# A change to a kernel

A Trainium2 kernel in Tile for eight cores. Each change is traced through the code before it is run; then its result is given, and at the end why.

## The inputs

From the reference program:

~~~python
D_MODEL = 1024
BATCH = 1
SEQ = 2048
DEPTH = 1
GRID_W = 64
CTX_LEN = 256
MIX_W = D_MODEL
HEAD_DIM = 64
GDN_W = MIX_W // 2
HGRN_W = MIX_W - GDN_W
GDN_HEADS = GDN_W // HEAD_DIM
HGRN_HEADS = HGRN_W // HEAD_DIM
CONV_W = 3
CHUNK = 64
D_FF = 4 * D_MODEL
N_MOD = 6
EPS = 1e-6
LB_FLOOR = 1e-30
IN_SIZES = (3 * GDN_W, GDN_W, 4 * GDN_HEADS, HGRN_W, HGRN_W, HGRN_W, HGRN_W, HGRN_W)
N_IN = 4 * GDN_W + 4 * GDN_HEADS + 5 * HGRN_W
kernel_name = 'hybrid_gdn_hgrn2_prefix_dit'
_drawn_inputs = setup_float32
def setup_float32(seed: int = 0) -> dict:
    key = jax.random.key(0)
    ks = jax.random.split(key, 20)
    nrm = lambda k, shape, s: jax.random.normal(k, shape, jnp.float32) * s
    x = nrm(ks[0], (BATCH, SEQ, D_MODEL), 1.0)
    c = nrm(ks[1], (BATCH, D_MODEL), 1.0)
    ctx = nrm(ks[2], (BATCH, CTX_LEN, D_MODEL), 1.0)
    c_ctx = nrm(ks[3], (D_MODEL,), 1.0)
    w_mod = nrm(ks[4], (DEPTH, D_MODEL, N_MOD * D_MODEL), D_MODEL ** -0.5)
    b_mod = nrm(ks[5], (DEPTH, N_MOD * D_MODEL), 0.02)
    norm1_g = 1.0 + nrm(ks[6], (DEPTH, D_MODEL), 0.05)
    norm2_g = 1.0 + nrm(ks[7], (DEPTH, D_MODEL), 0.05)
    w_in = nrm(ks[8], (DEPTH, D_MODEL, N_IN), D_MODEL ** -0.5)
    conv_w = nrm(ks[9], (DEPTH, CONV_W, 3 * GDN_W), CONV_W ** -0.5)
    a_log = jnp.log(jax.random.uniform(ks[10], (DEPTH, 2, GDN_HEADS), jnp.float32, 1.0, 16.0))
    dt_bias = jnp.log(jnp.expm1(jax.random.uniform(ks[11], (DEPTH, 2, GDN_HEADS), jnp.float32, 1e-3, 1e-1)))
    gdn_norm_g = 1.0 + nrm(ks[12], (DEPTH, HEAD_DIM), 0.05)
    hgrn_norm_g = 1.0 + nrm(ks[13], (DEPTH, HEAD_DIM), 0.05)
    lb_logits = nrm(ks[14], (DEPTH, 2, HGRN_W), 0.5)
    w_out = nrm(ks[15], (DEPTH, MIX_W, D_MODEL), MIX_W ** -0.5)
    w_mlp1 = nrm(ks[16], (DEPTH, D_MODEL, D_FF), D_MODEL ** -0.5)
    w_mlp2 = nrm(ks[17], (DEPTH, D_FF, D_MODEL), D_FF ** -0.5)
    final_g = 1.0 + nrm(ks[18], (D_MODEL,), 0.05)
    return {'x': x, 'c': c, 'ctx': ctx, 'c_ctx': c_ctx, 'w_mod': w_mod, 'b_mod': b_mod,
            'norm1_g': norm1_g, 'norm2_g': norm2_g, 'w_in': w_in, 'conv_w': conv_w,
            'a_log': a_log, 'dt_bias': dt_bias, 'gdn_norm_g': gdn_norm_g, 'hgrn_norm_g': hgrn_norm_g,
            'lb_logits': lb_logits, 'w_out': w_out, 'w_mlp1': w_mlp1, 'w_mlp2': w_mlp2, 'final_g': final_g}
def setup_float32(seed=0):
    import zlib
    import numpy as np
    out = dict(_drawn_inputs(seed))
    spreads = {}
    factors = {'ctx': 6.992, 'c_ctx': 5.646, 'gdn_norm_g': 3.738, 'hgrn_norm_g': 4.815}
    for name, (base, spread) in spreads.items():
        noise = np.random.default_rng([zlib.crc32(name.encode()), seed]).standard_normal(out[name].shape)
        drawn = base * np.exp(spread * noise) if base else spread * noise
        out[name] = __import__('jax').numpy.asarray(drawn.astype(out[name].dtype))
    for name, factor in factors.items():
        out[name] = (out[name] * factor).astype(out[name].dtype)
    return out
def setup_inputs():
    return {k: jnp.asarray(v).astype(jnp.bfloat16) for k, v in setup_float32(0).items()}
~~~

## The kernel

This version passes the check below. Parts that the changes do not touch are left out, as marked.

~~~python
import numpy as np
import ml_dtypes
import concourse.bass as bass
from concourse import mybir
from concourse.libnrt import PhysicalAddress, get_dma_mask_from_physical, logical_to_physical_core_id
from concourse.kernels.custom_comms.operand import DstId, remote_transfer
F32 = mybir.dt.float32
BF = mybir.dt.bfloat16
U16 = mybir.dt.uint16
AF = mybir.ActivationFunctionType
OP = mybir.AluOpType
PS = bass.MemoryType.PSUM
EPS = 1e-6
ALLG = [list(range(8))]
NCH = 36
C_ID, C_LST, C_INC, C_ALL, C_INCL, C_NEG, C_STR, C_LV, C_HM, C_DIAG, C_DUP, C_ONE = (
    0, 128, 256, 384, 512, 576, 640, 704, 1088, 1472, 1536, 1664)
C_TOT = 1792
def input_shard_spec():
    ax = ("core_a", "core_b", "hbm")
    return {
        "x": (None, ax, None),
        "ctx": (None, ax, None),
    }
# ... lines 25 to 46 left out
        same = (j // (2 * b)) == (i // (2 * b))
# ... lines 48 to 69 left out
def kernel(tc, ins, outs):
    nc = tc.nc
    out = outs[0]
    V, S, T, G = nc.vector, nc.scalar, nc.tensor, nc.gpsimd
# ... lines 74 to 76 left out
    SW = 4616
    def mm(o, lhsT, rhs, start=True, stop=True):
        return T.matmul(o, lhsT=lhsT, rhs=rhs, start=start, stop=stop, skip_group_check=True)
    def bc(ap, shape):
        return ap.to_broadcast(shape)
    pid = nc.sync.partition_id()
    from contextlib import ExitStack
    es = ExitStack()
    with es:
        cp = es.enter_context(tc.tile_pool(name="cst", bufs=1))
        sp = es.enter_context(tc.tile_pool(name="slots", bufs=1))
        pjp = es.enter_context(tc.tile_pool(name="pj", bufs=3, space=PS))
        pgp = es.enter_context(tc.tile_pool(name="pg", bufs=4, space=PS))
        chp = es.enter_context(tc.tile_pool(name="ch", bufs=1, space=PS))
        pring = chp.tile([128, 8, 64], F32, name="pring")
        def ps(name="ps"):
            return pgp.tile([128, 512], F32, name=name, tag="ps")
        def pj(name="pj"):
            return pjp.tile([128, 512], F32, name=name, tag="pj")
        def slot(i, name):
            return sp.tile([128, SW], BF, name=name, tag=f"s{i}")
        def fview(t):
            return t[:, 0:4608].bitcast(F32)
        xp = es.enter_context(ExitStack())
        P1 = tc.tile_pool(name="p1", bufs=1)
        cst = cp.tile([128, C_TOT], BF, name="cst")
        G.dma_start(out=cst[:, 128:], in_=c_dram[:, 128:])
        ident = cst[:, C_ID:C_ID + 128]
        LST = cst[:, C_LST:C_LST + 128]
        ALLB = cst[:, C_ALL:C_ALL + 128]
        vecs = cp.tile([38, 128], BF, name="vecs")
        modA = cp.tile([128, 8, 4], F32, name="modA")
        modB = cp.tile([128, 8, 4], F32, name="modB")
        moA = cp.tile([128, 4], F32, name="moA")
        moB = cp.tile([128, 4], F32, name="moB")
        mA = modA[:].rearrange("p r t -> p (r t)").rearrange("p (m k s) -> p m k s", m=2, k=8)
        mB = modB[:].rearrange("p r t -> p (r t)").rearrange("p (m k) -> p m k", m=4)
        vcol = cp.tile([128, 38], F32, name="vcol")
        sc = cp.tile([128, 8, 2], BF, name="sc")
        s1 = cp.tile([128, 8, 2], F32, name="s1")
        sh1 = cp.tile([128, 8, 2], BF, name="sh1")
        s2 = cp.tile([128, 8], F32, name="s2")
        cb = cp.tile([128, 10], F32, name="cb")
        ncb = cp.tile([128, 10], F32, name="ncb")
        gn = cp.tile([128, 1], BF, name="gn")
        gnf = cp.tile([128, 1], F32, name="gnf")
        al = cp.tile([128, 2], BF, name="al")
        lnq = cp.tile([128, 1], F32, name="lnq")
        epsc = cp.tile([128, 1], F32, name="epsc")
        mhalf = cp.tile([128, 1], F32, name="mhalf")
        cw = cp.tile([3, 192], BF, name="cw")
        cwc = cp.tile([128, 6], F32, name="cwc")
        diag = cp.tile([128, 3, 128], BF, name="diag")
        diagv = cp.tile([64, 3, 64], BF, name="diagv")
        selt = cp.tile([128, 4], F32, name="selt")
        mf = cp.tile([128, 3, 128], F32, name="mf")
        small = cp.tile([128, 16], F32, name="small")
        V.memset(epsc[:], EPS)
        zero = cp.tile([128, 1], BF, name="zero")
# ... lines 136 to 140 left out
        xTa = p1.tile([128, 8, 1024], BF, name="xTa")
        xTb = p1.tile([128, 8, 1280], BF, name="xTb")
        wl = p1.tile([128, 8, 608], BF, name="wl")
        wc = p1.tile([128, 8, 608], BF, name="wc")
        P0 = tc.tile_pool(name="p0", bufs=1)
        p0 = P0.__enter__()
        win = p0.tile([128, 8, 608], BF, name="win")
        wm = p0.tile([128, 8, 256], BF, name="wm")
        xs = p0.tile([128, 3, 1024], BF, name="xs")
        xTo = [p0.tile([128, 8, n], BF, name=f"xTo{n}") for n in (128, 160)]
        xn = p0.tile([128, 3, 1024], BF, name="xn")
# ... lines 152 to 165 left out
        WOFF = (512, 0, 1024, 1536, 2592, 3104, 3616, 2080, 4128)
        def load_win(*js):
            for j in js:
                sy.dma_start(out=win[:, :, j * 64:j * 64 + 64], in_=wv[:, :, bass.ds(pid * 64 + WOFF[j], 64)])
# ... lines 170 to 181 left out
        ET = mybir.EngineType
        MS = tc.manual_schedule(engines={ET.Activation, ET.PE, ET.DVE})
        MS.__enter__()
        S.preload_act_table_set("natural_log_exp_and_others")
        def norm_a(t):
            n = 128 if t < 2 else 32
            junk = p0.tile([128, 1024], BF, name="junk")
            S.activation(junk[0:n, :], xs[0:n, t, :], AF.Square, accum_out=small[0:n, t:t + 1])
            V.tensor_scalar(small[0:n, 4 + t:5 + t], small[0:n, t:t + 1], 1.0 / 1024, EPS, op0=OP.mult, op1=OP.add)
            G.tensor_tensor(small[0:n, 8 + t:9 + t], small[0:n, 4 + t:5 + t], mhalf[0:n, :], op=OP.pow)
        def norm_b(t):
            n = 128 if t < 2 else 32
            V.tensor_scalar(xn[0:n, t, :], xs[0:n, t, :], small[0:n, 8 + t:9 + t], None, op0=OP.mult)
        def norm_c(t):
            n = 128 if t < 2 else 32
            pt = pgp.tile([128, 8, 128], BF, name="pt", tag="ps")
            for k in range(8):
                T.transpose(pt[:, k, 0:n], xn[0:n, t, k * 128:k * 128 + 128], ident[0:n, 0:n])
            dst = xTo[0][:] if t == 0 else (xTo[1][:, :, 0:128] if t == 1 else xTo[1][:, :, 128:160])
            V.tensor_copy(dst, pt[:, :, 0:n])
        pv = pj()
        mm(pv[:, 0:38], vecs[:, :], ident[0:38, 0:38])
        V.tensor_copy(vcol[:], pv[:, 0:38])
        norm_a(0)
        cc_ = cp.tile([128, 16], F32, name="cc_")
# ... lines 207 to 215 left out
        norm_a(1)
        pm = pj()
        for t in range(2):
            for k in range(8):
# ... lines 220 to 247 left out
        UN = S5[:, 0:4608].rearrange("p (n t) -> p n t", t=128)
        ch = lambda ap: ap.rearrange("p (n t) -> p n t", t=64)
        kd, CT = ch(S6[:, 0:2304]), ch(S6[:, 2304:4608])
        QKT, PT = ch(S7[:, 0:2048]), ch(S7[:, 2048:4096])
# ... lines 252 to 257 left out
        def tpos(g):
            return 0 if g == 4 else 256 + 512 * g
        def proj_ctx(ti, al_=pj):
            m = 128 if ti < 4 else 96
            p = al_("pjc")
            for k in range(8):
                mm(p[0:m, 0:256], wc[:, k, ti * 128:ti * 128 + m], xg[1][:, :, k, 128:160], k == 0, k == 7)
            return p
        def proj_row(ti, u, i, al_=pj):
            m = 128 if ti < 4 else 96
            p = al_("pjr")
            for k in range(8):
                mm(p[0:m, :], wl[:, k, ti * 128:ti * 128 + m], xg[u][:, 4 * i:4 * i + 4, k, 0:128], k == 0, k == 7)
            return p
        def proj_col(ti, g):
            p = pj("pjq")
            pv_ = p[:].rearrange("p (c r u a) -> p c r u a", c=16, u=2, a=2)
            for u in range(2):
                for k in range(8):
                    rhs = xg[u][:, :, k, 0:128].rearrange("p r (a c) -> p c r a", c=64)[:, 16 * g:16 * g + 16]
                    mm(pv_[:, :, :, u, :], wl[:, k, ti * 128:ti * 128 + 128], rhs, k == 0, k == 7)
            return p
        def rowdst(ap, u, i):
            return ap.rearrange("p (r u t) -> p r u t", u=2, t=128)[:, 4 * i:4 * i + 4, u, :]
        def rt(ap):
            return ap.rearrange("p (r t) -> p r t", t=128)
        ROW = ((0, 0), (0, 1), (1, 0), (1, 1))
        GR = (4, 0, 1, 2, 3)
        def fold(c0, c1):
            for k in range(8):
                V.tensor_scalar(wl[:, k, c0:c1], win[:, k, c0:c1], s1[:, k, 0:1], None, op0=OP.mult)
        def fold_c(c0, c1):
            for k in range(8):
                S.activation(wc[:, k, c0:c1], win[:, k, c0:c1], AF.Copy, scale=s1[:, k, 1:2])
        def bias(ti):
            m = 128 if ti < 4 else 96
            pb = pj("pb")
            for k in range(8):
                mm(pb[0:m, 0:2], win[:, k, ti * 128:ti * 128 + m], sh1[:, k, :], k == 0, k == 7)
            V.tensor_copy(cb[0:m, 2 * ti:2 * ti + 2], pb[0:m, 0:2])
        def p_gate(u, i):
            p = proj_row(4, u, i, ps)
            hi = rowdst(abh[64:96, 256:2304], u, i)
            V.tensor_scalar(hi, rt(p[64:96, :]), cb[64:96, 8:9], None, op0=OP.add)
            V.scalar_tensor_tensor(rowdst(abl[64:96, 256:2304], u, i), rt(p[64:96, :]), cb[64:96, 8:9], hi,
                                   op0=OP.add, op1=OP.subtract)
            S.activation(rowdst(gate[0:64, :], u, i), rt(p[0:64, :]), AF.Identity, bias=cb[0:64, 8:9])
        def p_kq(u, i):
            p = proj_row(0, u, i, ps)
            V.tensor_scalar(rowdst(zkq_l[:, 1:2049], u, i), rt(p[:]), cb[:, 0:1], None, op0=OP.add)
        def p_val(u, i):
            p = proj_row(1, u, i)
            V.tensor_scalar(rowdst(zv_l[:, 1:2049], u, i), rt(p[0:64, :]), cb[0:64, 2:3], None, op0=OP.add)
            V.tensor_scalar(rowdst(gate[64:128, :], u, i), rt(p[64:128, :]), cb[64:128, 2:3], None, op0=OP.add)
# ... lines 312 to 322 left out
        fold_c(0, 128)
        pcw = pj("pcw")
        mm(pcw[:, 0:3], cw[:, 0:128], ident[0:3, 0:3])
        mm(pcw[0:64, 3:6], cw[:, 128:192], ident[0:3, 0:3])
# ... lines 327 to 335 left out
        alf = cp.tile([128, 2], F32, name="alf")
        V.tensor_copy(alf[:], al[:])
        selb = cp.tile([128, 4], BF, name="selb")
# ... lines 339 to 343 left out
        BATCH = ((0, 4), (4, 12), (28, 36), (12, 20), (20, 28))
        def c3(ap, nb):
            return ap.rearrange("p (n t) -> p n t", n=nb)
        def fl(ap):
            return ap.rearrange("p n t -> p (n t)")
        p_gate(1, 0)
        p_gate(1, 1)
        p = proj_ctx(4, ps)
        V.tensor_scalar(abh[64:96, 0:256], p[64:96, 0:256], cb[64:96, 9:10], None, op0=OP.add)
        V.scalar_tensor_tensor(abl[64:96, 0:256], p[64:96, 0:256], cb[64:96, 9:10], abh[64:96, 0:256],
                               op0=OP.add, op1=OP.subtract)
        pg = ps()
        pgv = pg[:, 0:72].rearrange("p (n a) -> p n a", a=4)
        for m in range(NCH // 2):
            mm(pgv[:, m, :], abh[64:96, m * 128:m * 128 + 128], selb[64:96, :], True, False)
            mm(pgv[:, m, :], abl[64:96, m * 128:m * 128 + 128], selb[64:96, :], False, True)
        g2 = cp.tile([128, 2, NCH], F32, name="g2")
        g2t = cp.tile([128, 2, NCH], F32, name="g2t")
        logg = cp.tile([128, NCH], F32, name="logg")
        beta = cp.tile([128, NCH], F32, name="beta")
        e3 = cp.tile([128, 3, NCH], F32, name="e3")
        neg = cp.tile([128, NCH], F32, name="neg")
        gst = cp.tile([128, NCH], F32, name="gst")
# ... lines 367 to 380 left out
        for c0, c1 in BATCH:
# ... lines 382 to 385 left out
        S.activation(beta[:], g2[:, 1, :], AF.Exp, scale=-1.0)
        p3 = ps()
        for a in range(3):
            mm(p3[:, a * NCH:a * NCH + NCH], mf[:, a, :], logg[:])
        S.activation(e3[:], p3[:, 0:3 * NCH].rearrange("p (a n) -> p a n", a=3), AF.Exp)
        V.tensor_scalar(neg[:], e3[:, 0, :], -1.0, None, op0=OP.mult)
        e3b = cp.tile([128, NCH], F32, name="e3b")
        V.tensor_tensor(e3b[:], e3[:, 1, :], beta[:], op=OP.mult)
        def steporder(dst, src):
            V.tensor_copy(dst[0:64, :], src[0:64, :])
            V.tensor_copy(dst[64:128, 0:4], src[64:128, 0:4][:, ::-1])
            V.tensor_copy(dst[64:128, 4:NCH], src[64:128, 4:NCH][:, ::-1])
        steporder(gst, e3[:, 2, :])
        p = proj_ctx(0, ps)
        V.tensor_scalar(zkq_c[:, 1:257], p[:, 0:256], cb[:, 1:2], None, op0=OP.add)
        for c0, c1 in BATCH:
            nb = c1 - c0
            w = nb * 64
            Gt = Gta[:, c0 * 64:c1 * 64]
            p = ps("dd")
            mm(p[:, 0:w], LST, Gt[:, 0:w], True, False)
            mm(p[:, 0:w], ident, bc(cst[:, C_NEG:C_NEG + 64].unsqueeze(1), [128, nb, 64]), False, True)
            S.activation(fl(dec[:, c0:c1, :]), p[:, 0:w], AF.Exp)
            if c0:
                pe = ps("eg")
                mm(pe[:, 0:w], ALLB, Gt[:, 0:w])
                S.activation(fl(EG[:, c0 - 4:c1 - 4, :]), pe[:, 0:w], AF.Exp)
        sqs = {}
        for g in GR:
            z, o, n = (zkq_c, 0, 256) if g == 4 else (zkq_l, 512 * g, 512)
            p = ps("cv")
            for a in range(3):
                mm(p[:, 0:n], diag[:, a, :], z[:, o + a:o + a + n], a == 0, a == 2)
# ... lines 419 to 429 left out
        for g in GR:
            n = 256 if g == 4 else 512
            p = ps("nr")
            mm(p[:, 0:n], ALLB, sqs[g][:, 0:n])
            rsf[g] = fview(S6)[:, tpos(g):tpos(g) + 512]
# ... lines 435 to 444 left out
        TP = tc.tile_pool(name="tmp", bufs=2, side="right")
        tp = TP.__enter__()
        for g in GR:
            n = 256 if g == 4 else 512
            sl = slice(tpos(g), tpos(g) + n)
            rs = tp.tile([128, 512], BF, name="rs")
# ... lines 451 to 454 left out
        F = fview(slot(0, "F"))
        LAG = 9
        def p_thread():
            for g in GR:
# ... lines 459 to 462 left out
                if g < 4:
                    gs = slice(g * 512, g * 512 + 512)
                    S.activation(q2[0:64, gs], p[64:128, :], AF.Silu, bias=cb[64:128, b:b + 1])
                    G.tensor_copy(q2[64:128, gs], q2[0:64, gs])
                yield
            for g in GR:
                p, n = (proj_ctx(2), 256) if g == 4 else (proj_col(2, g), 512)
# ... lines 470 to 473 left out
                V.tensor_scalar(F[:, sl], F[:, sl], 1e-30, None, op0=OP.add)
                yield
            for sl in (slice(0, 1024), slice(1024, 2048)):
                S.activation(gate[0:64, sl], gate[0:64, sl], AF.Sigmoid)
                yield
        pt_ = p_thread()
        for _ in range(3):
            next(pt_)
        MS.__exit__(None, None, None)
        MS = tc.manual_schedule(engines={ET.Activation})
        MS.__enter__()
        for g in GR:
            z, o, n = (zv_c, 0, 256) if g == 4 else (zv_l, 512 * g, 512)
            p = pj("cv")
            for a in range(3):
                mm(p[0:64, 0:n], diagv[:, a, :], z[:, o + a:o + a + n], a == 0, a == 2)
            S.activation(vh[0:64, tpos(g):tpos(g) + n], p[0:64, 0:n], AF.Silu)
        S.activation(gate[64:128, :], gate[64:128, :], AF.Silu)
        def eo(ap, b, t_):
            return ap.rearrange("p (a t b) -> p a t b", t=2, b=b)[:, :, t_, :]
        def gdn_batch(c0, c1, act=False):
# ... lines 495 to 500 left out
            Bm = tp.tile([128, 512], BF, name="Bm", bufs=3)
            G.tensor_tensor(dec[:, c0:c1, :], dec[:, c0:c1, :], col(beta[:, c0:c1]), op=OP.mult)
            V.tensor_tensor(c3(Bm[:, 0:w], nb), dec[:, c0:c1, :], bcc(cst[:, C_STR:C_STR + 64]), op=OP.mult)
            pk = ps("kk")
            for n in range(nb):
                for h in halves:
                    mm(pk[h, sn[n]], kqn[:, c0 + n, 0:64], kqn[:, c0 + n, 0:64])
            N = tp.tile([128, 512], BF, name="N", bufs=5)
            V.tensor_tensor(N[:, 0:w], pk[:, 0:w], Bm[:, 0:w], op=OP.mult)
            def level_mask(l, eng):
                Nl = tp.tile([128, 512], BF, name="Nl", bufs=6)
                eng.tensor_tensor(c3(Nl[:, 0:w], nb), c3(N[:, 0:w], nb),
                                  bcc(cst[:, C_LV + 64 * l:C_LV + 64 * l + 64]), op=OP.mult)
                return Nl
            N0 = level_mask(0, V)
            yield
            At = tp.tile([128, 512], BF, name="At", bufs=5)
            Bt = tp.tile([128, 512], BF, name="Bt", bufs=5)
            pa = ps("ia")
            dg = bcc(cst[:, C_DIAG:C_DIAG + 64])
            V.tensor_tensor(c3(Bt[0:64, 0:w], nb), c3(N0[0:64, 0:w], nb), dg[0:64], op=OP.add)
            V.tensor_tensor(c3(At[64:128, 0:w], nb), c3(N0[64:128, 0:w], nb), dg[64:128], op=OP.add)
            mm(pa[:, 0:w], ident, dg, True, False)
            for n in range(nb):
                e = n == nb - 1
                mm(pa[0:64, sn[n]], N0[0:64, sn[n]], i64, False, e)
                mm(pa[64:128, sn[n]], N0[64:128, sn[n]], j64, False, e)
            Nl = level_mask(1, V)
            S.activation(At[0:64, 0:w], pa[0:64, 0:w], AF.Copy)
            S.activation(Bt[64:128, 0:w], pa[64:128, 0:w], AF.Copy)
            yield
            for l in range(1, 6):
                b = 1 << l
                py = ps("iy")
                for n in range(nb):
                    mm(py[0:64, sn[n]], Nl[0:64, sn[n]], At[0:64, sn[n]])
                    mm(py[64:128, sn[n]], Nl[64:128, sn[n]], Bt[64:128, sn[n]])
                Yt = tp.tile([128, 512], BF, name="Yt", bufs=5)
                S.activation(Yt[:, 0:w], py[:, 0:w], AF.Copy)
                if l < 5:
                    Nl = level_mask(l + 1, V if l == 1 else G)
                yield
                pab = ps("iab")
                ha = slice(0, 128) if l < 5 else slice(64, 128)
                hb_ = slice(0, 128) if l < 5 else slice(0, 64)
                if act:
                    mm(pab[:], ident, bc(zero[:], [128, 512]), True, False)
                    mm(pab[ha, 0:w // 2], ident[ha, ha], eo(At[ha, 0:w], b, 0), False, False)
                    mm(pab[hb_, 256:256 + w // 2], ident[hb_, hb_], eo(Bt[hb_, 0:w], b, 1), False, False)
                for n in range(nb):
                    s_ = sn[n]
                    c_ = slice(n * 32, n * 32 + 32)
                    d_ = slice(256 + n * 32, 256 + n * 32 + 32)
                    st = not act
                    if l < 5:
                        mm(pab[0:64, c_], Bt[0:64, s_], eo(Yt[0:64, s_], b, 0), st)
                    mm(pab[64:128, c_], Yt[64:128, s_], eo(At[64:128, s_], b, 0), st)
                    mm(pab[0:64, d_], Yt[0:64, s_], eo(Bt[0:64, s_], b, 1), st)
                    if l < 5:
                        mm(pab[64:128, d_], At[64:128, s_], eo(Yt[64:128, s_], b, 1), st)
                Ae, Bo = eo(At[ha, 0:w], b, 0), eo(Bt[hb_, 0:w], b, 1)
                pA = pab[ha, 0:w // 2].rearrange("p (a b) -> p a b", b=b)
                pB = pab[hb_, 256:256 + w // 2].rearrange("p (a b) -> p a b", b=b)
                if act:
                    S.activation(Ae, pA, AF.Copy)
                    S.activation(Bo, pB, AF.Copy)
                else:
                    V.tensor_tensor(Ae, Ae, pA, op=OP.add)
                    V.tensor_tensor(Bo, Bo, pB, op=OP.add)
                if l == 2 and lat:
                    pq = ps("kq")
                    for n in range(nb):
                        for h in halves:
                            mm(pq[h, sn[n]], kqn[:, c0 + n, 0:64], kqn[:, c0 + n, 64:128])
                    V.tensor_tensor(fl(QKT[:, c0 - 4:c1 - 4, :]), pq[:, 0:w], fl(dec[:, c0:c1, :]), op=OP.mult)
                if l == 3 and lat:
                    pd = ps("qd")
                    mm(pd[:, 0:w], cst[0:64, C_DUP:C_DUP + 128], kqn[:, c0:c1, 64:128])
                    V.tensor_tensor(fl(PT[:, c0 - 4:c1 - 4, :]), pd[:, 0:w], fl(EG[:, c0 - 4:c1 - 4, :]), op=OP.mult)
                if l == 1:
                    pkt = ps("kt")
                    for n in range(nb):
                        for h in halves:
                            mm(pkt[h, sn[n]], kqn[:, c0 + n, 0:64], i64)
                    kT = tp.tile([128, 512], BF, name="kT", bufs=5)
                    S.activation(kT[:, 0:w], pkt[:, 0:w], AF.Copy)
                    G.tensor_tensor(UN[:, c0:c1, 64:128], c3(kT[:, 0:w], nb), col(neg[:, c0:c1]), op=OP.mult)
                    G.tensor_tensor(kd[:, c0:c1, :], c3(kT[:, 0:w], nb), col(e3b[:, c0:c1]), op=OP.mult)
                yield
            pvt = ps("vt")
            for n in range(nb):
                for h in halves:
                    mm(pvt[h, sn[n]], vh[0:64, (c0 + n) * 64:(c0 + n) * 64 + 64], i64)
            S.activation(UN[:, c0:c1, 0:64], c3(pvt[:, 0:w], nb), AF.Copy)
            yield
            for q_ in range(0, nb, 4):
                pu = ps("uw")
                for n in range(q_, q_ + 4):
                    o_ = slice((n - q_) * 128, (n - q_) * 128 + 128)
                    mm(pu[0:64, o_], Bt[0:64, sn[n]], UN[0:64, c0 + n, :])
                    mm(pu[64:128, o_], At[64:128, sn[n]], UN[64:128, c0 + n, :])
                S.activation(UN[:, c0 + q_:c0 + q_ + 4, :], pu[:].rearrange("p (n t) -> p n t", t=128), AF.Copy)
            yield
            pct = ps("ct")
            for n in range(nb):
                for h in halves:
                    mm(pct[h, sn[n]], UN[h, c0 + n, 64:128], kd[h, c0 + n, :])
            S.activation(fl(CT[:, c0:c1, :]), pct[:, 0:w], AF.Copy)
            if lat:
                yield
                ppt = ps("pt")
                mm(ppt[:, 0:w], ident, fl(PT[:, c0 - 4:c1 - 4, :]), True, False)
                for n in range(nb):
                    for h in halves:
                        mm(ppt[h, sn[n]], UN[h, c0 + n, 64:128], QKT[h, c0 + n - 4, :], False, n == nb - 1)
                S.activation(fl(PT[:, c0 - 4:c1 - 4, :]), ppt[:, 0:w], AF.Copy)
        fwd = list(range(NCH))
        bwd = [3, 2, 1, 0] + list(range(35, 3, -1))
        V.memset(SG[:, 0, :], 0.0)
        def gstep(t):
            pc = pring[:, t % 8, :]
            for h, n in ((halves[0], fwd[t]), (halves[1], bwd[t])):
                mm(pc[h, :], kd[h, n, :], UN[h, n, 0:64], True, False)
                mm(pc[h, :], CT[h, n, :], SG[h, t, :], False, True)
            V.scalar_tensor_tensor(SG[:, t + 1, :], SG[:, t, :], gst[:, t:t + 1], pc[:], op0=OP.mult, op1=OP.add)
        H = {}
        def h_thread():
            H["pool"] = tc.tile_pool(name="hp", bufs=1)
            H["hp"] = hp = H["pool"].__enter__()
            X = hp.tile([128, NCH, 64], BF, name="X")
            Y = hp.tile([128, NCH, 64], BF, name="Y")
            A = hp.tile([128, 16, 64], BF, name="A")
            kst = hp.tile([128, NCH, 64], BF, name="kst")
            hvT = hp.tile([128, NCH, 64], BF, name="hvT")
            tots = [F] + [hp.tile([128, 1152 >> l], F32, name=f"tot{l}")[:] for l in range(6)]
            Kc, Fc, qc = ch(Ks), ch(F), ch(q2)
            def hgrn_half(c0, c1):
                L0 = max(c0, 4)
                npair = (c1 - L0) // 2
                m0 = (L0 - 4) // 2
                if c0 == 0:
                    V.memset(X[0:64, 0:4, :], 0.0)
                    V.memset(Y[64:128, 0:4, :], 0.0)
                V.tensor_tensor(X[0:64, L0:c1, :], qc[0:64, L0 - 4:c1 - 4], Fc[0:64, L0:c1], op=OP.mult)
                G.tensor_tensor(Y[64:128, L0:c1, :], qc[64:128, L0 - 4:c1 - 4], Fc[64:128, L0:c1], op=OP.mult)
                V.tensor_copy(X[64:128, c0:c1], Kc[64:128, c0:c1])
                V.tensor_copy(Y[0:64, c0:c1], Kc[0:64, c0:c1])
                p = pj("dg")
                for m in range(npair):
                    for par in range(2):
                        n = L0 + 2 * m + par
                        mm(p[par * 64:par * 64 + 64, m * 64:m * 64 + 64], Kc[:, n, :], qc[:, n - 4, :])
                V.tensor_tensor(A[:, m0:m0 + npair, :], p[:, 0:npair * 64].rearrange("p (m t) -> p m t", t=64),
                                bc(cst[:, C_DIAG:C_DIAG + 64].unsqueeze(1), [128, npair, 64]), op=OP.mult)
                yield
                for l in range(6):
                    b = 1 << l
                    p, pq_ = pj("hf"), pj("hb")
                    for n in range(L0, c1):
                        m, par = (n - L0) // 2, (n - L0) % 2
                        h = halves[par]
                        Xo = eo(X[0:64, n, :], b, 1)
                        Ye = eo(Y[64:128, n, :], b, 0)
                        mm(p[h, m * 32:m * 32 + 32], Y[0:64, n, :], Xo)
                        mm(pq_[h, m * 32:m * 32 + 32], X[64:128, n, :], Ye)
                    tv = tots[l][:, (c0 * 64) >> l:(c1 * 64) >> l].rearrange("p (a t) -> p a t", t=2)
                    nb = (c1 - c0) * 64 // (2 * b)
                    Xo = eo(fl(X[:, c0:c1, :]), b, 1)
                    V.tensor_tensor(Xo, Xo, bc(tv[:, :, 0:1], [128, nb, b]), op=OP.mult)
                    Ye = eo(fl(Y[:, c0:c1, :]), b, 0)
                    G.tensor_tensor(Ye, Ye, bc(tv[:, :, 1:2], [128, nb, b]), op=OP.mult)
                    yield
                    V.tensor_tensor(tots[l + 1][:, (c0 * 64) >> (l + 1):(c1 * 64) >> (l + 1)], tv[:, :, 0], tv[:, :, 1],
                                    op=OP.mult)
                    o = C_HM + 64 * l
                    for t_, p_, oo in ((1, p, o), (0, pq_, o + 32)):
                        msk = cst[:, oo:oo + 32].bitcast(U16).unsqueeze(1)
                        V.copy_predicated(eo(fl(A[:, m0:m0 + npair, :]), b, t_), bc(msk, [128, npair, 32]),
                                          p_[:, 0:npair * 32].rearrange("p (m c) -> p m c", c=32))
            def hgrn_kv(c0, c1):
                pk = pj("tk")
                w = (c1 - c0) * 64
                for n in range(c0, c1):
                    s_ = slice((n - c0) * 64, (n - c0) * 64 + 64)
                    mm(pk[0:64, s_], Y[0:64, n, :], i64)
                    mm(pk[64:128, s_], X[64:128, n, :], j64)
                S.activation(fl(kst[:, c0:c1, :]), pk[:, 0:w], AF.Copy)
            def hgrn_v(c0, c1):
                pv2 = pj("tv")
                for n in range(c0, c1):
                    s_ = slice((n - c0) * 64, (n - c0) * 64 + 64)
                    for h in halves:
                        mm(pv2[h, s_], vh[64:128, n * 64:n * 64 + 64], j64)
                S.activation(fl(hvT[:, c0:c1, :]), pv2[:, 0:(c1 - c0) * 64], AF.Copy)
            for c0, c1 in BATCH:
                hgrn_v(c0, c1)
            yield from rr([hgrn_half(0, 20), hgrn_half(20, 36)])
            for c0, c1 in BATCH:
                hgrn_kv(c0, c1)
                yield
            fst = hp.tile([128, NCH], F32, name="fst")
            fst1 = hp.tile([128, NCH], F32, name="fst1")
            steporder(fst1, tots[6])
            V.memset(fst[:, 0:1], 0.0)
            V.tensor_copy(fst[:, 1:NCH], fst1[:, 0:NCH - 1])
            Cc = fview(slot(0, "Cc")).rearrange("p (v t) -> p v t", t=NCH)
            V.memset(Cc[:, :, 0:1], 0.0)
            for t0 in range(0, NCH - 1, 8):
                yield
                p = pj("hc")
                nt = min(8, NCH - 1 - t0)
                for t in range(t0, t0 + nt):
                    s_ = slice((t - t0) * 64, (t - t0) * 64 + 64)
                    for h, n in ((halves[0], fwd[t]), (halves[1], bwd[t])):
                        mm(p[h, s_], kst[h, n, :], hvT[h, n, :])
                S.activation(Cc[:, :, t0 + 1:t0 + 1 + nt], p[:, 0:nt * 64].rearrange("p (t v) -> p v t", v=64), AF.Copy)
            SH = hp.tile([128, 64, NCH], BF, name="SH")
            D0 = fview(slot(4, "D0"))
            for a in range(4):
                sl = slice(a * 16 * NCH, (a + 1) * 16 * NCH)
                G.tensor_copy(D0[:, sl].rearrange("p (v t) -> p v t", t=NCH), bc(fst[:].unsqueeze(1), [128, 16, NCH]))
            QP = hp.tile([128, 32, 64], BF, name="QP")
            G.tensor_copy(QP[0:64], X[0:64, 4:])
            G.tensor_copy(QP[64:128], Y[64:128, 4:])
            SHc = hp.tile([128, 64, 32], BF, name="SHc")
            for a in range(4):
                sl = slice(a * 16 * NCH, (a + 1) * 16 * NCH)
                va = slice(a * 16, a * 16 + 16)
                V.tensor_tensor_scan(SH[:].rearrange("p v t -> p (v t)")[:, sl], D0[:, sl],
                                     Cc.rearrange("p v t -> p (v t)")[:, sl], 0.0, op0=OP.mult, op1=OP.add)
                S.activation(SHc[0:64, va, :], SH[0:64, va, 4:NCH], AF.Copy)
                V.tensor_copy(SHc[64:128, va, :], SH[64:128, va, 4:NCH][:, :, ::-1])
            H.update(hvT=hvT, A=A, SHc=SHc, QP=QP)
        def rr(gens):
            gens = list(gens)
            while gens:
                for g_ in list(gens):
                    try:
                        next(g_)
                    except StopIteration:
                        gens.remove(g_)
                yield
        late = [gdn_batch(*BATCH[i]) for i in (3, 4)]
        for k, _ in enumerate(rr([rr([gdn_batch(*BATCH[i]) for i in (0, 1, 2)]), pt_])):
            if k >= LAG:
                for g_ in late:
                    next(g_)
        MS.__exit__(None, None, None)
        P1.__exit__(None, None, None)
        wm1 = slot(1, "wm1")[:, 0:4096].rearrange("p (k f) -> p k f", k=8)
        sy.dma_start(out=wm1, in_=wmv[:, :, bass.ds(pid * 512 + 2048, 512)])
        pm = ps()
        for t in range(4):
            for k in range(8):
                mm(pm[:, t:t + 1], wm1[:, k, t * 128:t * 128 + 128], sc[:, k, 0:1], k == 0, k == 7)
        V.tensor_tensor(moB[:], pm[:, 0:4], vcol[:, 34:38], op=OP.add)
        with tc.collective(replica_groups=ALLG, shared_outs=[modB[:]], sems=1) as cc:
            cc.remote_dma_broadcast_einops(modB[:], moB[:], remote_sem=cc.sems[0], repeat="R p f -> S p R f")
            cc.wait_inc(cc.sems[0], 16, acquire=[modB[:]])
        with tc.high_priority():
            for t in range(12):
                gstep(t)
        for _ in rr(late):
            pass
        TP.__exit__(None, None, None)
        with tc.high_priority():
            for t in range(12, NCH - 1):
                gstep(t)
        wp = es.enter_context(tc.tile_pool(name="wp", bufs=1, side="right"))
        wout = wp.tile([128, 8, 1024], BF, name="wout", tag="wout")
        wo = ins["w_out"][0]
        sy.dma_start(out=wout[0:64, :, :], in_=wo[512:1024, :].rearrange("(r p) d -> p r d", p=64))
        sy.dma_start(out=wout[64:128, :, :], in_=wo[0:512, :].rearrange("(r p) d -> p r d", p=64))
        xr = wp.tile([128, 2, 1024], BF, name="xr")
        sy.dma_start(out=xr[:], in_=xv)
        fgb = wp.tile([128, 1024], BF, name="fgb")
        sy.dma_start(out=fgb[:], in_=bc(ins["final_g"][:].rearrange("(o d) -> o d", o=1), [128, 1024]))
        yall = wp.tile([128, 8, 256], BF, name="yall")
        V.scalar_tensor_tensor(s2[:], mB[:, 2], 1.0, vcol[:, 8:16], op0=OP.add, op1=OP.mult)
        mbb = cp.tile([128, 2, 8], BF, name="mbb")
        mbc = []
        for mi, m in enumerate((0, 3)):
            t_ = cp.tile([128, 1024], BF, name=f"mbc{m}")
            V.tensor_copy(mbb[:, mi, :], mB[:, m, :])
            for hf in range(2):
                p = ps("mb")
                for k in range(4):
                    kk = hf * 4 + k
                    mm(p[:, k * 128:k * 128 + 128], bc(mbb[:, mi, kk:kk + 1], [128, 128]), ident)
                S.activation(t_[:, hf * 512:hf * 512 + 512], p[:], AF.Copy)
            mbc.append(t_)
        for _ in h_thread():
            pass
        hp = H["hp"]
        hvT, A, SHc, QP = H["hvT"], H["A"], H["SHc"], H["QP"]
        SGc = hp.tile([128, 32, 64], BF, name="SGc")
        for a in range(4):
            t0 = 4 + 8 * a
            S.activation(SGc[0:64, 8 * a:8 * a + 8, :], SG[0:64, t0:t0 + 8, :], AF.Copy)
            S.activation(SGc[64:128, 24 - 8 * a:32 - 8 * a, :], SG[64:128, t0:t0 + 8, :][:, ::-1, :], AF.Copy)
        OPL = tc.tile_pool(name="op", bufs=1, side="right")
        op = OPL.__enter__()
        yst = op.tile([128, 2048], BF, name="yst")
        gateP = op.tile([64, 2048], BF, name="gateP")
        def hv_(t_, g):
            return (t_[0:64, :].rearrange("p (r c) -> p c r", c=64)[:, 32 * (g // 2):32 * (g // 2) + 32, :]
                    .rearrange("p (i g2 e) r -> p i g2 e r", g2=2, e=2)[:, :, g % 2])
        def ier(ap):
            return ap.rearrange("p (i e r) -> p i e r", i=8, e=2)
        GO = (1, 2, 0, 3)
        for g in GO:
            S.activation(ier(gateP[:, g * 512:g * 512 + 512]), hv_(gate, g), AF.Copy, scale=gnf[0:64, :])
        V.tensor_scalar(gate[64:128, :], gate[64:128, :], gnf[64:128, :], None, op0=OP.mult)
        pos = {}
        for g in GO:
            po = pos[g] = ps("po")
            mm(po[:], ident, bc(zero[:], [128, 512]), True, False)
            for i in range(8):
                s_ = slice(i * 64, i * 64 + 64)
                n = 8 * g + i
                mm(po[64:128, s_], UN[:, n + 4, 0:64], QKT[:, n, :], False, False)
            for i in range(8):
                s_ = slice(i * 64, i * 64 + 64)
                nh = 16 * (g // 2) + 2 * i + (g % 2)
                h = halves[g % 2]
                mm(po[0:64, s_], hvT[h, nh + 4, :], A[h, nh // 2, :], False, False)
            for i in range(8):
                s_ = slice(i * 64, i * 64 + 64)
                n = 8 * g + i
                mm(po[64:128, s_], SGc[:, n, :], PT[:, n, :], False, True)
        MS2 = tc.manual_schedule(engines={mybir.EngineType.Activation})
        MS2.__enter__()
        def finish_a(g, h):
            sq = op.tile([128, 512], BF, name="osq", bufs=3)
            S.activation(sq[h, :], pos[g][h, :], AF.Square)
            return sq
        def finish_b(g, h, sq):
            gs = slice(g * 512, g * 512 + 512)
            po = pos[g]
            pn = pj("on")
            mm(pn[h, :], ALLB[h, h], sq[h, :])
            rs = op.tile([128, 512], F32, name="ors", bufs=2)
            rb = op.tile([128, 512], BF, name="orb", bufs=2)
            S.activation(rs[h, :], pn[h, :], AF.Ln, scale=1.0 / 64, bias=epsc[h, :])
            S.activation(rb[h, :], rs[h, :], AF.Exp, scale=-0.5)
            if h.start:
                V.tensor_tensor(rb[h, :], rb[h, :], gate[h, gs], op=OP.mult)
                V.tensor_tensor(yst[h, gs], po[h, :], rb[h, :], op=OP.mult)
            else:
                V.tensor_tensor(rb[h, :], rb[h, :], gateP[:, gs], op=OP.mult)
                V.tensor_tensor(hv_(yst, g), ier(po[h, :]), ier(rb[h, :]), op=OP.mult)
        sqs = [finish_a(g, halves[1]) for g in GO[:2]]
        S.preload_act_table_set("natural_log_exp_and_others")
        for j, g in enumerate(GO):
            finish_b(g, halves[1], sqs[j])
            if j + 2 < 4:
                sqs.append(finish_a(GO[j + 2], halves[1]))
        prev = None
        for g in GO:
            for i in range(8):
                s_ = slice(i * 64, i * 64 + 64)
                nh = 16 * (g // 2) + 2 * i + (g % 2)
                mm(pos[g][0:64, s_], SHc[:, :, nh], QP[:, nh, :], False, True)
            sq = finish_a(g, halves[0])
            if prev:
                finish_b(*prev)
            prev = (g, halves[0], sq)
        finish_b(*prev)
        MS2.__exit__(None, None, None)
        for r in range(8):
            V.tensor_tensor(wout[:, r, :], wout[:, r, :], mbc[0][:], op=OP.mult)
        with tc.collective(replica_groups=ALLG, shared_outs=[yall[:]], sems=1) as cc:
            (r0,) = cc.sems
            cc.remote_dma_broadcast_einops(yall[:], yst[:].rearrange("p (s f) -> p s f", s=8), remote_sem=r0,
                                           rearrange="R p S f -> S p R f")
            cc.wait_inc(r0, 16, acquire=[yall[:]])
        w1v = ins["w_mlp1"][0].rearrange("(k p) f -> p k f", p=128)
        w2v = ins["w_mlp2"][0].rearrange("(f p) d -> p f d", p=128)
        H["pool"].__exit__(None, None, None)
        OPL.__exit__(None, None, None)
        w1t, w2t = [], []
        for j, s in enumerate((1, 8, 2, 3, 4, 0, 6, 5)):
            w = slot(s, f"w1_{j}")[:, 0:4096].rearrange("p (k f) -> p k f", k=8)
            sy.dma_start(out=w, in_=w1v[:, :, j * 512:j * 512 + 512])
            w1t.append(w)
        m1 = es.enter_context(tc.tile_pool(name="m1", bufs=2, side="right"))
        lp = es.enter_context(tc.tile_pool(name="lp", bufs=1))
        for j in range(8):
            if j < 2:
                w = slot((7, 9)[j], f"w2_{j}")[:, 0:4096].rearrange("p (f d) -> p f d", f=4)
            else:
                w = lp.tile([128, 4, 1024], BF, name=f"w2_{j}")[:]
            if j:
                G.tensor_copy(w[0:1, 0, 0:1], yall[0:1, 0, 0:1])
            sy.dma_start(out=w, in_=w2v[:, j * 4:j * 4 + 4, :])
            w2t.append(w)
        x1 = m1.tile([128, 2, 1024], F32, name="x1", bufs=1)
        h2n = m1.tile([128, 2, 1024], BF, name="h2n", bufs=1)
        h2T = m1.tile([128, 8, 256], BF, name="h2T", bufs=1)
        sm2 = m1.tile([128, 16], F32, name="sm2", bufs=1)
        def sqsum(tt, hf, i=0):
            junk = m1.tile([128, 512], BF, name="junk")
            S.activation(junk[:], x1[:, tt, hf * 512:hf * 512 + 512], AF.Square,
                         accum_out=sm2[:, 4 * i + 2 * tt + hf:4 * i + 2 * tt + hf + 1])
        def rstd(tt, i=0):
            c = 4 * i + 2 * tt
            o = 8 + 2 * i + tt
            V.tensor_tensor(sm2[:, o:o + 1], sm2[:, c:c + 1], sm2[:, c + 1:c + 2], op=OP.add)
            V.tensor_scalar(sm2[:, o:o + 1], sm2[:, o:o + 1], 1.0 / 1024, EPS, op0=OP.mult, op1=OP.add)
            G.tensor_tensor(sm2[:, o + 4:o + 5], sm2[:, o:o + 1], mhalf[:], op=OP.pow)
            return sm2[:, o + 4:o + 5]
        for tt in range(2):
            for hf in range(2):
                p = ps("wo")
                fs = slice(hf * 512, hf * 512 + 512)
                for r in range(8):
                    mm(p[:], yall[:, r, tt * 128:tt * 128 + 128], wout[:, r, fs], r == 0, r == 7)
                V.tensor_tensor(x1[:, tt, fs], p[:], xr[:, tt, fs], op=OP.add)
                sqsum(tt, hf)
        for tt in range(2):
            r_ = rstd(tt)
            V.tensor_scalar(h2n[:, tt, :], x1[:, tt, :], r_, None, op0=OP.mult)
            pts = [pgp.tile([128, 8, 128], BF, name="pt", tag="ps") for _ in range(2)]
# ... lines 924 to 932 left out
        hT = wp.tile([128, 32, 256], BF, name="hT", tag="wout")
        def mlp1(f0, nf, t0, nt):
            p = pj("m1")
            for e in range(nf):
                f = f0 + e
                for k in range(8):
                    mm(p[:, e * nt:e * nt + nt], w1t[f // 4][:, k, (f % 4) * 128:(f % 4) * 128 + 128],
                       h2T[:, k, t0:t0 + nt], k == 0, k == 7)
            rl = m1.tile([128, 512], BF, name="rl")
            S.activation(rl[:], p[:], AF.Relu)
            rv = rl[:].rearrange("p (a t) -> p a t", a=nf)
            V.tensor_tensor(hT[:, f0:f0 + nf, t0:t0 + nt], rv, rv, op=OP.mult)
# ... lines 945 to 949 left out
        ost = m1.tile([128, 2, 1024], BF, name="ost", bufs=1)
        ov = out[0].rearrange("(r t p) d -> t p r d", t=2, p=128)
        sm3 = m1.tile([128, 2, 8], F32, name="sm3", bufs=1)
        def to_root(oal, tt):
            with tc.collective(replica_groups=ALLG, shared_outs=oal, sems=2, alternate_barrier_sems=True) as cc:
                for arm in tc.SwitchCoreId([ET.Pool], n=512):
# ... lines 956 to 959 left out
                    masks = [get_dma_mask_from_physical(q, root) for q in chip]
                    for hf in range(2):
                        cc.remote_dma_fused([remote_transfer(
                            dst_ids=[DstId(rid=pa.rid, pnc=pa.pnc)], dma_engine_mask=masks[r],
                            remote_sem=cc.sems[hf].sem, src=ost[:, tt, hf * 512:hf * 512 + 512], dst=oal[hf][:, r, :])])
                    if r == 0:
                        n = sum(bin(m_).count("1") for m_ in masks)
                        for hf in range(2):
                            cc.wait_inc(cc.sems[hf], n, acquire=[oal[hf]])
        for tt in range(2):
            parts = ((0, 512), (512, 1024)) if tt == 0 else ((0, 512), (512, 768), (768, 1024))
            last = len(parts) - 1
            acc = None
            for j, (a, b) in enumerate(parts):
                n = b - a
                pz = ps("z")
                for f in range(32):
                    mm(pz[:, 0:n], hT[:, f, tt * 128:tt * 128 + 128], w2t[f // 4][:, f % 4, a:b], f == 0, f == 31)
                tmp = m1.tile([128, 512], F32, name="tmpz")
                V.tensor_tensor(tmp[:, 0:n], pz[:, 0:n], mbc[1][:, a:b], op=OP.mult)
                V.tensor_tensor(x1[:, tt, a:b], x1[:, tt, a:b], tmp[:, 0:n], op=OP.add)
                junk = m1.tile([128, 512], BF, name="junk")
# ... lines 982 to 995 left out
            else:
                with tc.collective(replica_groups=ALLG, shared_outs=oal, sems=2) as cc:
                    for hf in range(2):
                        cc.remote_dma_broadcast_einops(oal[hf], ost[:, tt, hf * 512:hf * 512 + 512],
                                                       remote_sem=cc.sems[hf], repeat="R p f -> S p R f")
                    for hf in range(2):
                        cc.wait_inc(cc.sems[hf], 16, acquire=[oal[hf]])
            for hf in range(2):
                sy.dma_start(out=ov[tt][:, :, hf * 512:hf * 512 + 512], in_=oal[hf])
~~~

## The check

Each version is built for the chip and then run in the instruction-level simulator with its race detector on. The run must end, and the outputs must be finite and agree with the reference within bounds. A version can fail by a data race, a semaphore race, a deadlock, NaN or inf, wrong values, a read of memory that it has not written, or a refusal by the build. The simulator fills memory that was never written with NaN and refuses most reads of bytes that still belong to an earlier tile. Tile gives a tile its slot at its first write; tiles of one tag take their slots in the order in which the code first writes them, while other ready work may be reordered; a deadlock over slots is found when the kernel is built. The race detector takes semaphore waits and drains, with what follows from them, as order. Queue order serves between TensorE's matmuls and transposes, except in the row-tile case below; on another engine it does not order a compute instruction's write after an earlier compute instruction's read, whatever the distance. It also counts as data races, when nothing orders them, two engines on one PSUM bank and 32-partition quadrant, reads included; two matmuls from different row tiles of one tiling mode into one bank and quadrant; and two Pool instructions in which different Q7 cores both read or both write the same 16 partitions, the cores being counted from each operand's start partition. A wait on an engine's compute instruction covers its earlier compute instructions. Most reads of SBUF or PSUM bytes last written under another tensor's name are refused, padding included.

## Change 1, to the kernel above

~~~diff
--- before.py
+++ after.py
@@ -655,7 +655,8 @@
                 yield
                 for l in range(6):
                     b = 1 << l
-                    p, pq_ = pj("hf"), pj("hb")
+                    p = pj("hfb")
+                    pq_ = p[:, 256:512]
                     for n in range(L0, c1):
                         m, par = (n - L0) // 2, (n - L0) % 2
                         h = halves[par]
~~~

### Trace

1. The diff has one hunk, in `hgrn_half`, inside `for l in range(6)`. Two PSUM tiles, `pj("hf")` and `pj("hb")`, become one tile `p = pj("hfb")`, and `pq_ = p[:, 256:512]` is a view of its upper half. The tag stays `pj` (pool of 3 bufs, one 2 KiB bank each). No semaphores, SBUF buffers or shapes elsewhere change.

2. Column ranges. For `hgrn_half(0, 20)`: L0 = 4, npair = (20-4)//2 = 8. For `hgrn_half(20, 36)`: L0 = 20, npair = 8. Thus m runs 0..7, and `p[h, m * 32:m * 32 + 32]` covers columns 0..255. `pq_[h, m * 32:m * 32 + 32]` covers 0..255 of the view, which is 256..511 of the tile. The reads are `p_[:, 0:npair * 32]` = 0..255 of each. The halves are disjoint and exactly fill 512 fp32, one bank.

3. Is the view legal as an operand? `pj` returns a tile; `p[:, 256:512]` is an AP. `pq_[h, a:b]` slices that AP again, and `pq_[:, 0:256].rearrange(...)` rearranges it. The kernel slices APs the same way with `Gt[:, 0:w]` on `Gta[...]`, and `ident[0:38, 0:38]`. The name `pq_` in the tuple `((1, p, o), (0, pq_, o + 32))` serves both types, as both accept slicing. This closes.

4. Accumulate flags. `mm` defaults to start=True, stop=True, so every matmul is its own group with first_mm. By the Trainium skill's PSUM page, first_mm clears has_written bits over the bank and written quadrants, not data, then overwrites its own output. No matmul here accumulates, so clearing the bits of the other half loses nothing.

5. Row tiles. The two matmuls are
`mm(p[h, ...], Y[0:64, n, :], Xo)` with Xo from `X[0:64, n, :]`, and
`mm(pq_[h, ...], X[64:128, n, :], Ye)` with Ye from `Y[64:128, n, :]`.
The first contracts over partitions 0..63, row tile 0; the second over 64..127, row tile 64. Each has K = 64 and M = 64: the stationary is [64, 64], the output is 64 partitions at `h`. Both are in the same 64x64 tiling mode at tile positions (0, h) and (64, h).

6. Which bank do they write? Before: `hf` and `hb` were separate tiles, hence separate banks. Row tile 0 wrote one bank and row tile 64 wrote the other. After: both write the one bank of `hfb`, and for the same n the same `h`, hence the same two quadrants. First trip, l = 0, n = 4: m = 0, par = 0, h = halves[0] (partitions 0..63, by `halves[0]` used with `kd[h...]` and `finish_a`'s `h.start`). Matmul one: row tile 0, quadrants 0 and 1, columns 0..31. Matmul two immediately after: row tile 64, quadrants 0 and 1, columns 256..287. Middle n = 11: par = 1, quadrants 2 and 3, both row tiles. Last n = 19: the same.

7. Does anything order the two? Both are TensorE instructions issued back to back. The Trainium skill's PSUM page states that different row tiles cannot access one bank at once, that software must synchronise them, and that two such writes into one bank and quadrant raise the collision. The check exempts queue order between TensorE instructions except across row tiles. Tile gives two TensorE instructions queue order only, which does not suffice across row tiles. No semaphore wait that proves the first matmul complete stands between the pair: the operands X and Y were written before.

8. Does the passing code mix row tiles in one bank elsewhere, so that the rule would not apply? In `hgrn_kv`, `pk[0:64]` comes from rows 0..63 and `pk[64:128]` from rows 64..127: same bank, different quadrants. `gstep` likewise: `kd[h]`, output `pc[h]`. In `pos[g]`, `po[64:128]` takes `UN[:, n + 4, 0:64]` with full K = 128, and `po[0:64]` full K too. In `gdn_batch` the py pair goes by quadrant. Each keeps one row tile of the 64-row mode per bank and quadrant, consistent with the rule; `hf` and `hb` were separate for that reason.

9. Other candidates. Slots: with one tile per level rather than two, pj pressure falls, so a slot deadlock is less likely. V reads both halves in `copy_predicated` after the matmuls; Tile tracks that by semaphores. Values on an in-order execution would be the same. No unwritten columns are read.

10. Weighing: the pair in step 6 occurs for every n at every level on every core, independent of scheduling, and nothing orders it. The forecast is a PSUM conflict reported as a data race between two matmuls from row tiles 0 and 64 in the `hfb` bank; the build has no evident reason to refuse first.

Verdict before the run: it fails with a data race (chance of passing: 4 in 100).

### Result

The version failed with a data race.

~~~text
concourse.bass_interp.WorkerRaceCondition: Worker process crashed during simulation: 1 (exit code 1), 2 (exit code 1), 3 (exit code 1), 4 (exit code 1), 5 (exit code 1), 6 (exit code 1), 7 (exit code 1), 8 (exit code 1)
Worker 1 raised bass_rust.PsumBankConflict: PSUM bank conflict (core 0): PE WRITE(hfb_3320) and the earlier PE WRITE(hfb_3320) both use PSUM bank 2, partitions 0-31, and nothing orders them: the earlier instruction is PE instruction #3819 and engine PE is only synchronized with PE instructions through #3715. PSUM collision: two Tensor Engine matmuls from different row tiles (stationary operands at SBUF partitions 0 and 64, tiling mode 64x64) write the same PSUM bank quadrant (partitions 0-63 and 0-63) without ordering. The PE array runs different row tiles of one tiling mode concurrently; on t [cut]
Prior Instruction I-3321 :  PE Matmult out=[dt.float32@hfb_3320_set:[[512, 64], [1, 32]]] in=[dt.bfloat16@X_3181_set+257:[[2304, 64], [2, 32]], dt.bfloat16@Y_3182_set+256:[[2304, 64], [1, 64]]] start_tensor_calc=True stop_tensor_calc=True tile_size=(64, 64) tile_position=(0, 0) ldweights=False  layer=timed_kernel
Current Instruction I-3322 :  PE Matmult out=[dt.float32@hfb_3320_set+256:[[512, 64], [1, 32]]] in=[dt.bfloat16@Y_3182_set+147712:[[2304, 64], [2, 32]], dt.bfloat16@X_3181_set+147712:[[2304, 64], [1, 64]]] start_tensor_calc=True stop_tensor_calc=True tile_size=(64, 64) tile_position=(64, 0) ldweights=False  layer=timed_kernel
Prior Instruction Traceback:
File "kernel.py", line 793, in kernel
for _ in h_thread():
File "kernel.py", line 698, in h_thread
yield from rr([hgrn_half(0, 20), hgrn_half(20, 36)])
File "kernel.py", line 740, in rr
next(g_)
File "kernel.py", line 665, in hgrn_half
~~~

## Trying a fix

Steps 6 and 7 found this fault. The message's pair I-3321 at `tile_position=(0, 0)` and I-3322 at `(64, 0)`, offset +256, is their first n: both write bank 2 of `hfb_3320`, partitions 0-31 included, while PE is synchronized only through #3715, short of #3819.

~~~diff
--- before.py
+++ after.py
@@ -658,10 +658,19 @@
                     p = pj("hfb")
                     pq_ = p[:, 256:512]
+                    def put(t_, p_, oo):
+                        msk = cst[:, oo:oo + 32].bitcast(U16).unsqueeze(1)
+                        V.copy_predicated(eo(fl(A[:, m0:m0 + npair, :]), b, t_), bc(msk, [128, npair, 32]),
+                                          p_[:, 0:npair * 32].rearrange("p (m c) -> p m c", c=32))
+                    o = C_HM + 64 * l
                     for n in range(L0, c1):
                         m, par = (n - L0) // 2, (n - L0) % 2
                         h = halves[par]
                         Xo = eo(X[0:64, n, :], b, 1)
+                        mm(p[h, m * 32:m * 32 + 32], Y[0:64, n, :], Xo)
+                    put(1, p, o)
+                    for n in range(L0, c1):
+                        m, par = (n - L0) // 2, (n - L0) % 2
+                        h = halves[par]
                         Ye = eo(Y[64:128, n, :], b, 0)
-                        mm(p[h, m * 32:m * 32 + 32], Y[0:64, n, :], Xo)
                         mm(pq_[h, m * 32:m * 32 + 32], X[64:128, n, :], Ye)
                     tv = tots[l][:, (c0 * 64) >> l:(c1 * 64) >> l].rearrange("p (a t) -> p a t", t=2)
@@ -674,9 +683,5 @@
                     V.tensor_tensor(tots[l + 1][:, (c0 * 64) >> (l + 1):(c1 * 64) >> (l + 1)], tv[:, :, 0], tv[:, :, 1],
                                     op=OP.mult)
-                    o = C_HM + 64 * l
-                    for t_, p_, oo in ((1, p, o), (0, pq_, o + 32)):
-                        msk = cst[:, oo:oo + 32].bitcast(U16).unsqueeze(1)
-                        V.copy_predicated(eo(fl(A[:, m0:m0 + npair, :]), b, t_), bc(msk, [128, npair, 32]),
-                                          p_[:, 0:npair * 32].rearrange("p (m c) -> p m c", c=32))
+                    put(0, pq_, o + 32)
             def hgrn_kv(c0, c1):
                 pk = pj("tk")
~~~

The forward `copy_predicated` waits for every row-tile-0 matmul, and the first row-tile-64 matmul must wait for that read, since Tile serializes two engines on one bank of a tensor. That orders the pair through VectorE. Operands are still read before `X` and `Y` are scaled, and the masked writes keep their order. One `pj` tile per level adds no slot pressure. The main risk is that Tile might not link the disjoint columns. Chance of passing: 88 in 100.

The patched version passed the check.

The run confirms the patch in the simulator; it was not run on a chip. The patch cures the fault and keeps the single `hfb` tile. VectorE's `put(1, p, o)` now stands between the two row tiles' matmuls, an order that one bank needs. Given up is the overlap of a level's forward and backward matmuls within one `hgrn_half`. No second place to mend shows in the printed code.

## Why change 1 failed

The deciding rule is in the Trainium skill's PSUM page and in the message: different row tiles of one tiling mode may not write one bank and quadrant unordered. Before the change, `pj("hf")` and `pj("hb")` gave the two matmuls separate banks.

The fault is real on a chip too: for such a pair in flight together the PSUM page gives error 1004, measured at 4 or more fp32 columns per matmul, and these write 32. This kernel on a chip: not run.

The trace in hindsight. The forecast was right. Steps 5 to 7 decided it.

Step 8 is false where it says "`po[0:64]` full K too": `mm(po[0:64, s_], hvT[h, nh + 4, :], A[h, nh // 2, :], ...)` has K = 64, with `h = halves[g % 2]`. Its conclusion survives, since within one g that bank takes a single 64-row tile on partitions 0-63, and the `SHc` product and the opening `mm(po[:], ident, ...)` have K = 128.

Step 6 is false where it cites `finish_a`'s `h.start`: that test is in `finish_b`.

The results bear out step 3: the build accepted the sliced view in the failing version and in the patched version. The definition of `halves` is in left-out lines; step 6 inferred `halves[0]` from its uses, and the message's partitions 0-63 confirm it.

To carry over. When two PSUM tiles are merged into one bank, compare the tiling modes, the start partitions of the matmuls' stationary operands and the quadrants written: disjoint columns do not separate writes from different row tiles of one mode, here 0 and 64, into the same quadrant, and issue order on TensorE does not order them. Another engine's read of the first half does, if it waits for the first group of matmuls and the second group waits for it, as Tile arranges here.
